# A change to a kernel

A Trainium2 kernel in raw Bass. Each change is traced through the code before it is run; then its result is given, and at the end why.

## The inputs

From the reference program:

~~~python
D_MODEL = 1024
BATCH = 1
SEQ = 128
DEPTH = 2
DEC_BATCH = 1
DEC_SEQ = 512
PAST_LEN = 128
GRID_W = 64
MLA_HEADS = 8
Q_LORA = 384
KV_LORA = 256
QK_NOPE = 64
QK_ROPE = 32
V_HEAD = 64
MLA_W = MLA_HEADS * V_HEAD
SOFTMAX_SCALE = (QK_NOPE + QK_ROPE) ** -0.5
ROPE_BASE = 10000.0
Q_BLOCK = 128
CONV_W = 256
CONV_K = 31
GMLP_W = 256
GMLP_GROUPS = 4
GMLP_CHUNK = 128
POOL_W = 256
POOL_WINDOWS = (2, 4, 8, 16)
POOL_GROUPS = 4
N_BRANCH = 4
D_FF = 2816
FFN_K = 3
NORM_EPS = 1e-6
OFF_KV = Q_LORA
OFF_CONV = OFF_KV + KV_LORA + QK_ROPE
OFF_GMLP = OFF_CONV + 2 * CONV_W
OFF_POOL = OFF_GMLP + 2 * GMLP_W
OFF_GATE = OFF_POOL + POOL_W
D_IN = OFF_GATE + N_BRANCH * D_MODEL
kernel_name = "hybrid_diffusion_parallel_mla_conv_gmlp_pool_step"
~~~

The reference program's inputs, by name, type and shape:

~~~text
x_prompt: float32 [1, 128, 1024]
x_sample: float32 [1, 512, 1024]
cache_ckv: float32 [1, 2, 128, 256]
cache_kpe: float32 [1, 2, 128, 32]
c: float32 [1, 1024]
c_ctx: float32 [1024]
ada_w: float32 [2, 1024, 6144]
ada_b: float32 [2, 6144]
pre_mix_g: float32 [2, 1024]
post_mix_g: float32 [2, 1024]
pre_ffn_g: float32 [2, 1024]
post_ffn_g: float32 [2, 1024]
w_in: float32 [2, 1024, 6048]
b_gate: float32 [2, 4096]
q_norm_g: float32 [2, 384]
w_q_b: float32 [2, 384, 768]
kv_norm_g: float32 [2, 256]
w_kv_b: float32 [2, 256, 1024]
w_o_mla: float32 [2, 512, 1024]
conv_dw: float32 [2, 31, 256]
conv_dw_b: float32 [2, 256]
conv_ln_g: float32 [2, 256]
conv_ln_b: float32 [2, 256]
w_conv_out: float32 [2, 256, 1024]
gmlp_ln_g: float32 [2, 256]
gmlp_ln_b: float32 [2, 256]
gmlp_ws: float32 [2, 4, 128, 128]
gmlp_bs: float32 [2, 4, 128]
w_gmlp_out: float32 [2, 256, 1024]
pool_w: float32 [2, 4, 64, 64]
pool_scale: float32 [2, 256]
w_pool_out: float32 [2, 256, 1024]
w_out: float32 [2, 1024, 1024]
ffn_up: float32 [2, 1024, 5632]
ffn_dw: float32 [2, 3, 5632]
ffn_dw_b: float32 [2, 5632]
ffn_down: float32 [2, 2816, 1024]
~~~

## The kernel

This version passes the check below. Parts that the changes do not touch are left out, as marked.

~~~python
from contextlib import ExitStack
import numpy as np
import concourse.bass as bass
from concourse import mybir
from concourse.alu_op_type import AluOpType as ALU
F32 = mybir.dt.float32
F32R = mybir.dt.float32r
I32 = mybir.dt.int32
ACT = mybir.ActivationFunctionType
AX = mybir.AxisListType
P = 128
DEPTH = 2
D_MODEL = 1024
DC = D_MODEL // P
SEQ, DEC_SEQ, PAST = 128, 512, 128
GRID_W = 64
HEADS, QK_NOPE, QK_ROPE, V_HEAD = 8, 64, 32, 64
QK = QK_NOPE + QK_ROPE
SOFTMAX_SCALE = QK ** -0.5
ROPE_BASE = 10000.0
Q_LORA, KV_LORA = 384, 256
QC, KVC = Q_LORA // P, KV_LORA // P
# ... lines 23 to 34 left out
SAMPLE0 = SEQ + 2
TOK = SAMPLE0 + DEC_SEQ + 2
HALF = TOK // 2
REGIONS = ((0, SEQ, 0), (SAMPLE0, DEC_SEQ, 1))
# ... lines 39 to 41 left out
NKEY = KEYS + SEQ
# ... lines 43 to 61 left out
ADA = 3 * DC
ADA_MIX, ADA_G = 2 * DC, DC
ADA_LOADS = 4
ADA_SLOTS, ADA_PARTS = 2, 3
# ... lines 66 to 68 left out
N_PAIRS = HEADS // 2
# ... lines 70 to 88 left out
SQ_HEAD, SQ_P1, SQ_OUT, SQ_GAP2, SQ_DOWN, SQ_LAYER = 0, 8, 13, 21, 29, 37
# ... lines 90 to 93 left out
PCOL, NPARAM = {}, 0
# ... lines 95 to 104 left out
def trunk_kernel(nc, x_in, cond_in, w_ada, w_lin, w_merge, w_pair, params_in, tables_in, ctx_ckv, ctx_kpe, const_in,
                 y_out, ckv_out, kpe_out):
    with ExitStack() as ctx:
# ... lines 108 to 121 left out
        ones = const[:, P:2 * P]
# ... lines 123 to 128 left out
        cond = sb("cond", 2 * DC, shape=[DC, 2])
# ... lines 130 to 141 left out
        def u(name, start, words, dt=F32, shape=None):
            assert start % 8 == 0 and start + words <= U_WORDS, (name, start + words, U_WORDS)
            return sb(name, words, dt, u0 + 4 * start, shape)
        yb = u("yb", 0, DC * TOK, shape=[DC, TOK])
        qa = u("qa", 0, QC * TOK, shape=[QC, TOK])
        ckv = u("ckv", 1936, KVC * NKEY, shape=[KVC, NKEY])
        v_pair = u("v_pair", 3472, NKEY, shape=[6, P])
        q_raw = u("q_raw", 4240, 2 * TOK, shape=[2, TOK])
        q_rot = u("q_rot", 5528, 2 * DEC_SEQ, shape=[2, DEC_SEQ])
        k_t = u("k_t", 6552, 2 * NKEY, shape=[2, NKEY])
        probs = u("probs", 8088, 2 * KEYS, shape=[2, KEYS])
        probs_t = u("probs_t", 9368, 5 * DEC_SEQ, shape=[5, DEC_SEQ])
        probs_tp = u("probs_tp", 11928, SEQ)
        diag_kv = u("diag_kv", 12056, NBLK * P, shape=[NBLK, P])
        kv_raw = u("kv_raw", 9368, KVC * TOK, shape=[KVC, TOK])
# ... lines 157 to 170 left out
        mg_hi = u("mg_hi", A_END, DC * TOK, F32R, shape=[DC, TOK])
        mg_lo = u("mg_lo", A_END + DC * TOK, DC * TOK, F32R, shape=[DC, TOK])
        E0 = A_END + 2 * DC * TOK
        sq = u("sq", E0, 2 * TOK, shape=[2, TOK])
# ... lines 175 to 180 stand in the diff
        gate_t = u("gate_t", E0, 4 * TOK, shape=[4, TOK])
        macc = u("macc", E0 + 4 * TOK, TOK)
        mtmp = u("mtmp", E0 + 3224, TOK)
        ws_t = u("ws_t", E0 + 3872, 4 * P)
        pw = u("pw", E0 + 4512, 10 * P)
# ... lines 186 to 190 left out
        ada_raw = u("ada_raw", E0 + 3872, ADA_SLOTS * D_MODEL, shape=[ADA_SLOTS, D_MODEL])
        ada_part = u("ada_part", E0 + 3872 + ADA_SLOTS * D_MODEL, ADA_PARTS * 2 * P, shape=[ADA_PARTS, 2, P])
        a_hi = u("a_hi", F0, 2 * TOK, F32R, shape=[2, TOK])
        a_lo = u("a_lo", F0 + 2 * TOK, 2 * TOK, F32R, shape=[2, TOK])
        ps = ctx.enter_context(nc.psum_tensor("ps", [P, 8, 512], F32))
        def pset(s):
            return ps[:, 2 * s:2 * s + 2, :]
        def halves(s, lo=0, hi=P):
            return ps[lo:hi, 2 * s:2 * s + 2, 0:HALF]
        def line(s, n, lo=0, hi=P):
            return pset(s).rearrange("p a b -> p (a b)")[lo:hi, 0:n]
        def region(s, g, lo=0, hi=P):
            return ps[lo:hi, 2 * s + g, 0:(SEQ, DEC_SEQ)[g]]
        def two(ap):
            return ap.rearrange("p (a b) -> p a b", a=2)
        def sem(name):
            return ctx.enter_context(nc.semaphore(name))
# ... lines 208 to 213 left out
        set_full = [sem(f"set_full{s}") for s in range(4)]
        set_empty = [sem(f"set_empty{s}") for s in range(4)]
        layer_free = sem("layer_free")
        par_loaded = sem("par_loaded")
# ... lines 218 to 223 stand in the diff
        conv1_done = sem("conv1_done")
        ctx_loaded = sem("ctx_loaded")
        pw_loaded = sem("pw_loaded")
        pw_used = sem("pw_used")
        halo_zero = sem("halo_zero")
        cond_tanh = sem("cond_tanh")
        cond_ready = sem("cond_ready")
# ... lines 231 to 250 left out
        q_part = sem("q_part")
# ... lines 252 to 274 left out
        def ring_round(L, phase, k):
            return L * RING_LAYER + (RING0[phase] + k)
        def set_use(L, phase, s, k):
# ... lines 278 to 283 stand in the diff
        @block.sync
        def _(sp):
            sp.dma_start(const[:, :], const_in).then_inc(const_in_place, 16)
            sp.dma_start(cond[:, :, :], cond_in).then_inc(const_in_place, 16)
# ... lines 288 to 295 left out
            with sp.Fori(0, DEPTH) as L:
# ... lines 297 to 301 left out
                sp.dma_start(ckv[:, :, DEC_SEQ:KEYS], ctx_ckv[bass.ds(L, 1)].rearrange("a p c n -> (a p) c n")).then_inc(ctx_loaded, 16)
                for hd in range(2):
                    sp.dma_start(k_t[QK_NOPE:QK, hd, DEC_SEQ:KEYS], ctx_kpe[bass.ds(L, 1)].rearrange("a p n -> (a p) n")).then_inc(ctx_loaded, 16)
                sp.dma_start(ws_t[:, :], tables_in[bass.ds(L, 1), :, 1024:1536].rearrange("a p n -> (a p) n")).then_inc(ws_loaded, 16)
                load_linear(L, "p1", 2, P1_BLOCKS // SLOTS - 2)
                for p in range(N_PAIRS):
                    sp.wait_ge(pw_used, L * N_PAIRS + (p + 1))
                    sp.dma_start(pw[:, :], w_pair[bass.ds(L * N_PAIRS + p, 1)].rearrange("a p n -> (a p) n")).then_inc(pw_loaded, 16)
                with sp.Fori(0, DC) as d:
                    at = 0
                    for b, n in enumerate(MERGE_SIZES):
# ... lines 313 to 325 left out
        def _(pool):
# ... lines 327 to 368 left out
        def _(pe):
            def begin(L, phase, s, k):
                pe.wait_ge(set_empty[s], set_use(L, phase, s, k + 1))
            def product(L, phase, r, s, blocks, rhs, k_wait=None):
                total = sum(n for _, _, n in blocks)
                k = 0
                for b, (slot, nth, n) in enumerate(blocks):
                    pe.wait_ge(w_split[slot], ring_round(L, phase, nth + 1) + r)
# ... lines 377 to 386 left out
                    last.then_inc(set_full[s] if b == len(blocks) - 1 else w_used[slot], 1)
            def h_part(k):
                return h_hi[:, k, :], h_lo[:, k, :]
            def first_group(L, phase, rhs, k_wait):
                for k in range(DC):
# ... lines 392 to 394 left out
                    for s in range(4):
# ... lines 396 to 400 left out
                        if k == DC - 1:
                            last.then_inc(set_full[s], 1)
                    if k < DC - 1:
                        last.then_inc(w_used[k % SLOTS], 1)
            def ada(n, part, s, at=0):
                pe.wait_ge(ada_summed, n)
                for g in range(2):
                    pe.matmul(ps[:, 2 * s, HALF + at + g:HALF + at + g + 1], ada_part[:, part, g, :], ones[:, 0:1], start=True, stop=True)
            def two_blocks(j):
                return [((2 * j) % SLOTS, 2 * j // SLOTS, TILES), ((2 * j + 1) % SLOTS, (2 * j + 1) // SLOTS, TILES)]
            def sum_over_partitions(L, phase, s, k, n, src=sq_sum):
                begin(L, phase, s, k)
                pe.wait_ge(sum_ready, n)
                for b in range(NBLK):
                    last = pe.matmul(ps[:, 2 * s, b:b + 1], src[:, BLOCK_COL[b]:BLOCK_COL[b] + P], ones[:, 0:1],
                                     start=True, stop=True)
                last.then_inc(set_full[s], 1)
            def spread(L, phase, s, k, n, src=diag):
                begin(L, phase, s, k)
                pe.wait_ge(diag_ready, n)
                pe.matmul(ps[:, 2 * s, 0:P], ones, src[:, 0, :], start=True, stop=True)
                pe.matmul(ps[:, 2 * s + 1, :], ones, src[:, 1:NBLK, :].rearrange("p a b -> p (a b)"),
                          start=True, stop=True).then_inc(set_full[s], 1)
# ... lines 424 to 426 left out
            def x_rms(L, phase, k, n_diag, sq0):
                begin(L, phase, 3, 0)
                pe.matmul(ps[:, 6, 0:NBLK], ident, zeros, start=True, stop=False)
                for c in range(DC):
                    pe.wait_ge(sq_ready, L * SQ_LAYER + (sq0 + c + 1))
                    for b in range(NBLK):
                        last = pe.matmul(ps[:, 6, b:b + 1], sq[:, c % 2, BLOCK_COL[b]:BLOCK_COL[b] + P], ones[:, 0:1],
                                         start=False, stop=(c == DC - 1 and b == NBLK - 1))
                    last.then_inc(sq_used if c < DC - 1 else set_full[3], 1)
                spread(L, phase, 1, k, n_diag + 1)
            pe.wait_ge(const_in_place, 32)
            pe.wait_ge(cond_ready, 1)
# ... lines 439 to 448 stand in the diff
                uses = [0, 0, 0, 0]
                def p1_tile(t):
                    s = P1_SET[t]
# ... lines 452 to 473 left out
                for b in range(NBLK):
                    s, bank = (0, b // 2) if b < 4 else (1, 0)
# ... lines 476 to 478 left out
                    for c in range(2):
                        last = pe.transpose(ps[:, 2 * s + bank, (b % 2) * 256 + c * P:(b % 2) * 256 + (c + 1) * P],
                                            br[:, c, BLOCK_COL[b]:BLOCK_COL[b] + P], ident)
                    if b >= 3:
                        last.then_inc(set_full[s], 1)
# ... lines 484 to 487 left out
                for c in range(2):
                    begin(L, "p1", c, uses[c])
                    uses[c] += 1
                    for b in range(NBLK):
                        for g in range(2):
                            out = ps[64 * g:64 * g + 64, 2 * c + min(b, 1), max(b - 1, 0) * P:max(b - 1, 0) * P + P]
                            last = pe.matmul(out, tok_major[:, b, c * P + 64 * g:c * P + 64 * g + 64],
                                             ws_t[:, (2 * c + g) * P:(2 * c + g + 1) * P], start=True, stop=True)
                    last.then_inc(set_full[c], 1)
                p1_tile(14)
                p1_tile(15)
# ... lines 499 to 518 stand in the diff
                    for b in range(6):
                        for k in range(KVC):
                            last = pe.matmul(ps[:, 2 + b // 4, (b % 4) * P:(b % 4 + 1) * P], ckv[:, k, b * P:(b + 1) * P],
                                             pw[:, (8 + k) * P:(9 + k) * P], start=(k == 0), stop=(k == KVC - 1))
                    last.then_inc(set_full[1], 1)
                def scores(p, i, use):
                    hd, j, s = i // 5, i % 5, i % 2
                    pe.wait_ge(set_empty[s], use(s, i // 2) + 1)
                    if j == 0:
                        pe.wait_ge(q_ready, (L * N_PAIRS + p) * 2 + (hd + 1))
                        pe.wait_ge((k_ready, k2_ready)[hd], L * N_PAIRS + p + 1)
                    if j < 4:
                        pe.matmul(ps[:, 2 * s, :], q_rot[0:QK, hd, j * P:(j + 1) * P], k_t[0:QK, hd, 0:DEC_SEQ],
                                  start=True, stop=True)
                        last = pe.matmul(ps[:, 2 * s + 1, 0:PAST], q_raw[0:QK, hd, SAMPLE0 + j * P:SAMPLE0 + (j + 1) * P],
                                         k_t[0:QK, hd, DEC_SEQ:KEYS], start=True, stop=True)
                    else:
                        last = pe.matmul(ps[:, 2 * s, 0:SEQ], q_raw[0:QK, hd, 0:SEQ], k_t[0:QK, hd, KEYS:NKEY],
                                         start=True, stop=True)
                    last.then_inc(set_full[s], 1)
                def transposes(p, i, use):
                    pe.wait_ge(set_empty[2], use(2, i) + 1)
                    pe.wait_ge(probs_ready, (L * N_PAIRS + p) * 10 + (i + 1))
                    for b in range(5 if i % 5 < 4 else 1):
                        last = pe.transpose(ps[:, 4 + b // 4, (b % 4) * P:(b % 4 + 1) * P], probs[:, i % 2, b * P:(b + 1) * P], ident)
                    last.then_inc(set_full[2], 1)
                def weighted(p, hd, use):
                    pe.wait_ge(set_empty[3], use(3, hd) + 1)
                    pe.wait_ge(pt_ready, (L * N_PAIRS + p) * 10 + 5 * (hd + 1))
                    if hd == 0:
                        pe.wait_ge(v_ready, L * N_PAIRS + p + 1)
                    vs = slice(hd * V_HEAD, (hd + 1) * V_HEAD)
                    for b in range(5):
                        pe.matmul(ps[0:V_HEAD, 7, :], v_pair[:, b, vs], probs_t[:, b, :], start=(b == 0), stop=(b == 4))
                    pe.matmul(ps[0:V_HEAD, 6, 0:SEQ], v_pair[:, 5, vs], probs_tp[:, :], start=True, stop=True).then_inc(set_full[3], 1)
                def pair(p, use, expand_next):
                    scores(p, 0, use)
                    scores(p, 1, use)
# ... lines 557 to 573 stand in the diff
                    pe.wait_ge(pool_ready, L * 2 + (c + 1))
                    w = tables[:, 768 + c * P:768 + (c + 1) * P]
                    for j in range(2):
                        last = pe.matmul(ps[:, 2 * (2 + c) + j, 0:HALF], w, br[:, 8 + c, j * HALF:(j + 1) * HALF], start=True, stop=True)
                    last.then_inc(set_full[2 + c], 1)
                with pe.Fori(0, N_PAIRS - 1) as p:
                    pair(p, lambda s, k: set_use(L, "pair", s, k) + p * PAIR_USES[s], True)
                pe.wait_ge(conv_done, L + 1)
                pe.wait_ge(conv1_done, L + 1)
                for b in range(NBLK):
                    s, bank = (0, b // 2) if b < 4 else (1, 0)
                    if b in (0, 4):
                        begin(L, "ln", s, 0)
                    at = 0 if b == 0 else SEQ + HALO + (b - 1) * P
                    for c in range(2):
                        last = pe.transpose(ps[:, 2 * s + bank, (b % 2) * 256 + c * P:(b % 2) * 256 + (c + 1) * P],
                                            conv_acc[:, c, at:at + P], ident)
                    if b >= 3:
                        last.then_inc(set_full[s], 1)
                pair(N_PAIRS - 1, lambda s, k: set_use(L, "lastpair", s, k), False)
                pe.wait_ge(conv_norm, L + 1)
                for c in range(2):
                    begin(L, "lnback", 2 + c, 0)
                    for b in range(NBLK):
                        last = pe.transpose(ps[:, 2 * (2 + c) + min(b, 1), max(b - 1, 0) * P:max(b - 1, 0) * P + P],
                                            conv_tok[:, b, c * P:(c + 1) * P], ident)
                    last.then_inc(set_full[2 + c], 1)
                with pe.Fori(0, DC) as d:
                    b0 = gate = 0
                    for s, half, branch in MERGE_PLAN:
# ... lines 604 to 606 left out
                        pe.wait_ge(set_empty[s], set_use(L, "merge", s, half + 1) + d * 2)
# ... lines 608 to 632 left out
                with pe.Fori(0, FFC // 2 - 1) as i:
                    for j in range(4):
                        pe.wait_ge(set_empty[j], set_use(L, "up", j, 2) + i)
# ... lines 636 to 639 left out
                def down_chunk(pass_, chunk, nth, slot, par_, start, stop):
                    pe.wait_ge(w_split[slot], ring_round(L, "down", 1) + nth)
                    pe.wait_ge(a_ready, L * (2 * FFC) + chunk + 1)
                    for s in range(4):
# ... lines 644 to 653 left out
                        if stop:
                            last.then_inc(set_full[s], 1)
                    if not stop:
                        last.then_inc(w_used[slot], 1)
# ... lines 658 to 668 left out
        def _(ac):
            def full(L, phase, s, k):
                ac.wait_ge(set_full[s], set_use(L, phase, s, k + 1))
# ... lines 672 to 674 left out
            def release_after_square(s, L, n, i=0):
                ac.wait_ge(sq_ready, L * SQ_LAYER + (n + 1) + i)
                ac.sem_inc(set_empty[s], 1)
# ... lines 678 to 699 left out
            ac.activation(cond_t[:, :, :], cond[:, :, :], ACT.Tanh, scale=0.5).then_inc(cond_tanh, 1)
            def load_ada(slot, L, n, i=0):
                row = L * (2 * ADA) + (ADA_MIX + n) + i
                ac.dma_start(ada_raw[:, slot, :], w_ada[bass.ds(row, 1)].rearrange("a p n -> (a p) n")).then_inc(ada_loaded[slot], 16)
            def keep_ada(s, dst, at=0):
                ac.activation(dst, ps[:, 2 * s, HALF + at:HALF + at + 2], ACT.Copy).then_inc(mod_ready, 1)
            def column(t, k):
                return t[:, bass.ds(k, 1), :].rearrange("p a b -> p (a b)")
            for i in range(ADA_LOADS):
                part = slice(i * ADA_MIX // ADA_LOADS, (i + 1) * ADA_MIX // ADA_LOADS)
                ac.dma_start(ada_pre[:, part, :], w_ada[part].rearrange("a p n -> p a n")).then_inc(ada_pre_loaded[i], 16)
            full(0, "head", 0, -1)
            ac.activation(mod[:, 0:ADA_MIX, :].rearrange("p a b -> p (a b)"), ps[:, 0, 0:2 * ADA_MIX], ACT.Copy).then_inc(mod_ready, 1)
            ac.wait_ge(mod_ready, 1)
            ac.sem_inc(mod_ready, ADA_MIX - 1)
            ac.sem_inc(set_empty[0], 1)
            ac.sem_inc(layer_free, 1)
            with ac.Fori(0, DEPTH) as L:
# ... lines 718 to 726 left out
                for t in range(QC + KVC):
                    s = tile_done(t)
                    dst = qa[:, t, :] if t < QC else kv_raw[:, t - QC, :]
                    ac.activation(two(dst), halves(s), ACT.Copy).then_inc(p1_copied, 1)
                    square(two(sq[:, t % 2, :]), halves(s), L, SQ_P1 + t, t == 0)
                    release_after_square(s, L, SQ_P1 + t)
                def copied(s):
                    ac.wait_ge(set_empty[s], set_use(L, "p1", s, uses[s] + 1))
                    ac.sem_inc(p1_copied, 1)
                s = tile_done(5)
                ac.activation(two(kpe_raw[64:P, :]), halves(s, 64, P), ACT.Copy).then_inc(set_empty[s], 1)
                copied(s)
                for c in range(2):
                    s = tile_done(6 + c)
                    ac.activation(two(br[:, c, :]), halves(s), ACT.Gelu).then_inc(set_empty[s], 1)
                    ac.wait_ge(set_empty[s], set_use(L, "p1", s, uses[s] + 1))
# ... lines 743 to 745 left out
                for c in range(2):
                    s = tile_done(8 + c)
                    ac.activation(two(br[:, 6 + c, :]), halves(s), ACT.Gelu).then_inc(set_empty[s], 1)
                for c in range(2):
                    s = tile_done(10 + 3 * c)
                    ac.activation(two(br[:, 2 + c, :]), halves(s), ACT.Tanh, scale=0.5).then_inc(set_empty[s], 1)
                    s = tile_done(11 + 3 * c)
                    ac.activation(two(br[:, 4 + c, :]), halves(s), ACT.Copy).then_inc(set_empty[s], 1)
# ... lines 754 to 756 left out
                    p0, in_first = 2 * EDGE + SEQ, HALF - SAMPLE0
                    ac.activation(pool_x[:, EDGE:EDGE + SEQ], ps[:, 2 * s, 0:SEQ], ACT.Copy)
                    ac.activation(pool_x[:, p0:p0 + in_first], ps[:, 2 * s, SAMPLE0:HALF], ACT.Copy)
                    ac.activation(pool_x[:, p0 + in_first:p0 + DEC_SEQ], ps[:, 2 * s + 1, 0:DEC_SEQ - in_first], ACT.Copy)\
                        .then_inc(set_empty[s], 1)
                    copied(s)
                assert uses == [4, 4, 6, 6], uses
# ... lines 764 to 781 stand in the diff
                    ac.sem_inc(pw_used, 1)
                def exp_item(p, i, use):
                    n, s, keys = (L * N_PAIRS + p) * 10 + (i + 1), i % 2, KEYS if i % 5 < 4 else SEQ
# ... lines 785 to 789 left out
                def copy_item(p, i, use):
                    j = i % 5
                    ac.wait_ge(set_full[2], use(2, i) + 1)
                    if i == 0:
                        ac.wait_ge(attn_ready, (L * N_PAIRS + p) * 2 + 1)
                    if i == 5:
                        ac.wait_ge(set_full[3], use(3, 0) + 1)
                    if j < 4:
                        ac.activation(probs_t[:, :, j * P:(j + 1) * P], line(2, KEYS).rearrange("p (a b) -> p a b", a=5),
                                      ACT.Copy).then_inc(pt_ready, 1)
                    else:
                        ac.activation(probs_tp[:, :], line(2, SEQ), ACT.Copy).then_inc(pt_ready, 1)
                    ac.wait_ge(pt_ready, (L * N_PAIRS + p) * 10 + (i + 1))
                    ac.sem_inc(set_empty[2], 1)
                def pair(p, use, expand_next):
                    for i in range(11):
                        if i < 10:
# ... lines 807 to 815 stand in the diff
                        .then_inc(set_empty[2 + c], 1)
                with ac.Fori(0, N_PAIRS - 1) as p:
                    pair(p, lambda s, k: set_use(L, "pair", s, k) + p * PAIR_USES[s], True)
                pair(N_PAIRS - 1, lambda s, k: set_use(L, "lastpair", s, k), False)
                def convolution_branch():
                    for c in range(2):
                        full(L, "lnback", 2 + c, 0)
                        for c0, m, g in REGIONS:
                            last = ac.activation(br[:, 4 + c, c0:c0 + m], region(2 + c, g), ACT.Identity,
                                                 scale=par[:, PCOL["conv_ln_g"] + c:PCOL["conv_ln_g"] + c + 1],
                                                 bias=par[:, PCOL["conv_ln_b"] + c:PCOL["conv_ln_b"] + c + 1])
                        last.then_inc(set_empty[2 + c], 1)
                        ac.wait_ge(set_empty[2 + c], set_use(L, "lnback", 2 + c, 2))
                        for c0, m, g in REGIONS:
                            last = ac.activation(hx[:, c, c0:c0 + m], br[:, 4 + c, c0:c0 + m], ACT.Tanh, scale=0.5)
# ... lines 831 to 835 left out
                for n, c in enumerate(SPLIT_ORDER):
# ... lines 837 to 839 left out
                    ac.activation(br_hi[:, c, :], br[:, c, :], ACT.Copy).then_inc(br_part, 1)
                ac.wait_ge(br_ready, (L + 1) * 10)
                with ac.Fori(0, DC) as d:
                    for b, (s, k) in enumerate((s, k) for s, k, branch in MERGE_PLAN if branch is None):
                        ac.wait_ge(set_full[s], set_use(L, "merge", s, k + 1) + d * 2)
# ... lines 845 to 850 left out
                        ac.activation(two(gate_t[:, b, :]), halves(s), ACT.Tanh, scale=0.5, bias=half_gate[:, bass.ds(d + BRANCHES[b] * DC, 1)])\
# ... lines 852 to 855 left out
                    ac.activation(chunk(mg_hi, d), macc[:, :], ACT.Copy, scale=0.5).then_inc(mg_part, 1)
                ac.wait_ge(mg_ready, (L + 1) * DC)
                for i in range(2):
                    for j in range(4):
                        full(L, "out", j, i)
                        if i or j == 3:
                            ac.sem_inc(w_used[(2 * j + 1) % SLOTS], 1)
# ... lines 863 to 871 stand in the diff
                    for j in range(4):
                        q = j // 2
                        ac.wait_ge(set_full[j], set_use(L, "up", j, 1) + i)
# ... lines 875 to 882 left out
                        ac.activation(two(up_x[:, j, 2:2 + TOK]), halves(j), ACT.Copy).then_inc(up_copied, 1)
                        ac.wait_ge(up_copied, L * (2 * FFC) + (j + 1) + i * 4)
                        ac.sem_inc(set_empty[j], 1)
                        if j % 2 == 1:
# ... lines 887 to 890 left out
                            ac.activation(up_t[:, q, :], up_y[:, 2 * q, :], ACT.Tanh, scale=0.5).then_inc(up_tanh, 1)
                def hi_part(n, k, i=0):
# ... lines 893 to 897 left out
                    ac.activation(a_hi[:, n % 2, :], src, ACT.Copy).then_inc(a_part, 1)
# ... lines 899 to 902 left out
                def outputs(q):
                    for s in range(4):
                        full(L, "down", s, q)
                        if s == 3:
# ... lines 907 to 915 stand in the diff
                        hi_part(n0, 0)
                        outputs(0)
                        hi_part(n0 + 1, 1)
# ... lines 919 to 925 left out
        def _(dv):
            def full(L, phase, s, k):
                dv.wait_ge(set_full[s], set_use(L, phase, s, k + 1))
            def chunk(t, k):
                return t[:, bass.ds(k, 1), :].rearrange("p a b -> p (a b)")
            def add_square(sums, b, L, n, i=0):
                dv.wait_ge(sq_ready, L * SQ_LAYER + (n + 1) + i)
                dv.tensor_tensor(sums[:, :], sums[:, :], sq[:, b, :], ALU.add).then_inc(sq_used, 1)
                dv.drain()
            def inverse_root(src, scale):
                dv.tensor_scalar(var_e, src, scale, EPS, ALU.mult, ALU.add)
                dv.drain()
                dv.tensor_scalar(rstd.bitcast(I32), var_e.bitcast(I32), -0.5, 1597463007.0, ALU.mult, ALU.add)
                dv.drain()
                for _ in range(3):
                    dv.tensor_tensor(nw_a, rstd, rstd, ALU.mult)
                    dv.drain()
                    dv.scalar_tensor_tensor(out=nw_b, in0=nw_a, scalar=-0.5, in1=var_e, op0=ALU.mult, op1=ALU.mult)
                    dv.drain()
                    dv.scalar_tensor_tensor(out=rstd, in0=nw_b, scalar=1.5, in1=rstd, op0=ALU.add, op1=ALU.mult)
                    dv.drain()
            def diagonals(dst):
                dv.tensor_tensor(dst[:, :, :], ident[:, None, :].broadcast_to([P, NBLK, P]),
                                 rstd[:, :, None].broadcast_to([P, NBLK, P]), ALU.mult).then_inc(diag_ready, 1)
            def rms(L, phase, s, k, width, dst):
                full(L, phase, s, k)
# ... lines 952 to 971 stand in the diff
                dv.drain()
                g = par[:, PCOL[post_g]:PCOL[post_g] + DC, None].broadcast_to([P, DC, 2])
                dv.tensor_tensor(mod_g[:, :, :], mod[:, tile:tile + ADA_G, :], g, ALU.mult)
                dv.drain()
            def update_x(L, phase, n_inv):
                rms(L, phase, 1, 0, D_MODEL, diag)
                dv.wait_ge(inv_ready, n_inv)
                for c in range(DC + 1):
                    if c < DC:
                        for c0, m, g in REGIONS:
                            dv.scalar_tensor_tensor(out=yb[:, c, c0:c0 + m], in0=yb[:, c, c0:c0 + m], scalar=mod_g[:, c, g:g + 1],
                                                    in1=inv_rms[:, c0:c0 + m], op0=ALU.mult, op1=ALU.mult)
                    if 1 <= c <= DC:
                        for c0, m, g in REGIONS:
                            last = dv.tensor_tensor(x[:, c - 1, c0:c0 + m], x[:, c - 1, c0:c0 + m], yb[:, c - 1, c0:c0 + m], ALU.add)
                        last.then_inc(x_new, 1)
                    dv.drain()
            def next_h(L, phase, n, n_inv, n_mod, tile, ada_tile, pre_g):
                if phase == "head":
                    dv.wait_ge(par_loaded, (L + 1) * 32)
                    dv.tensor_scalar(half_gate[:, :], par[:, PCOL["b_gate"]:PCOL["b_gate"] + 4 * DC], 0.5, None, ALU.mult)
                dv.wait_ge(mod_ready, n_mod)
                m = mod[:, tile:tile + ADA_MIX, :]
                bias = par[:, PCOL["ada_b"] + ada_tile:PCOL["ada_b"] + ada_tile + ADA_MIX, None].broadcast_to([P, ADA_MIX, 2])
                dv.tensor_tensor(m, m, bias, ALU.add)
                dv.drain()
                g = par[:, PCOL[pre_g]:PCOL[pre_g] + DC, None].broadcast_to([P, DC, 2])
                dv.scalar_tensor_tensor(out=mod_a[:, :, :], in0=mod[:, tile + DC:tile + 2 * DC, :], scalar=1.0, in1=g, op0=ALU.add, op1=ALU.mult)
# ... lines 1000 to 1019 left out
            def layernorm(L, phase, k, dst):
                def src(b):
                    return ps[:, b // 2, (b % 2) * 256:(b % 2) * 256 + 256]
# ... lines 1023 to 1031 left out
                for b in range(NBLK):
                    dv.tensor_scalar(dst[:, b, :], src(b), mean_var[:, b, 0:1], rstd[:, b:b + 1], ALU.subtract, ALU.mult)
# ... lines 1034 to 1036 left out
            def rotate(dst, pe_rows, swapped_rows):
                dv.scalar_tensor_tensor(out=hx[64:96, 0, 0:DEC_SEQ], in0=pe_rows, scalar=1.0, in1=rope[64:96, :], op0=ALU.mult, op1=ALU.mult)
                dv.scalar_tensor_tensor(out=hx[64:96, 1, 0:DEC_SEQ], in0=swapped_rows, scalar=1.0, in1=rope[96:P, :], op0=ALU.mult, op1=ALU.mult)
                dv.drain()
                return dv.tensor_tensor(dst, hx[64:96, 0, 0:DEC_SEQ], hx[64:96, 1, 0:DEC_SEQ], ALU.add)
# ... lines 1042 to 1045 left out
            for c in (SEQ, TOK - 2):
                dv.memset(h_hi[:, :, c:c + 2].bitcast(F32), 0.0)
                dv.memset(h_lo[:, :, c:c + 2].bitcast(F32), 0.0)
            dv.wait_ge(cond_tanh, 1)
            dv.tensor_scalar(cond_t[:, :, :], cond_t[:, :, :], 0.5, 0.5, ALU.mult, ALU.add)
            dv.drain()
# ... lines 1052 to 1057 stand in the diff
                dv.memset(sq_sum_kv[:, :], 0.0)
                dv.memset(pool_x[:, :], 0.0)
                dv.drain()
                dv.sem_inc(pool_x_free, 1)
                for c in range(QC):
                    add_square(sq_sum, c % 2, L, SQ_P1 + c)
                dv.sem_inc(sum_ready, 1)
                for c in range(KVC):
                    add_square(sq_sum_kv, (QC + c) % 2, L, SQ_P1 + QC + c)
                dv.sem_inc(sum_ready, 1)
                dv.wait_ge(p1_copied, L * 10 + 6)
                rotate(k_t[64:96, 0, 0:DEC_SEQ], kpe_raw[64:96, SAMPLE0:SAMPLE0 + DEC_SEQ], kpe_raw[96:P, SAMPLE0:SAMPLE0 + DEC_SEQ])
                for hd in range(2):
                    dv.tensor_copy(k_t[64:96, hd, KEYS:NKEY], kpe_raw[64:96, 0:SEQ])
                dv.drain()
                dv.tensor_copy(k_t[64:96, 1, 0:DEC_SEQ], k_t[64:96, 0, 0:DEC_SEQ])
# ... lines 1074 to 1077 left out
                for c in range(QC):
                    for c0, m, g in REGIONS:
                        dv.scalar_tensor_tensor(out=qa[:, c, c0:c0 + m], in0=qa[:, c, c0:c0 + m], scalar=par[:, PCOL["q_norm_g"] + c:PCOL["q_norm_g"] + c + 1],
                                                in1=region(0, g), op0=ALU.mult, op1=ALU.mult)
# ... lines 1082 to 1084 left out
                for c in range(KVC):
                    for c0, m, g in REGIONS:
                        to = 0 if g else KEYS
                        dv.scalar_tensor_tensor(out=ckv[:, c, to:to + m], in0=kv_raw[:, c, c0:c0 + m], scalar=par[:, PCOL["kv_norm_g"] + c:PCOL["kv_norm_g"] + c + 1],
# ... lines 1089 to 1156 left out
                def expand(p, use, k):
                    n = L * N_PAIRS + p
                    for hd in range(2):
                        dv.wait_ge(q_part, n * 2 + (hd + 1))
                        sample = slice(SAMPLE0, SAMPLE0 + DEC_SEQ)
                        rotate(q_rot[64:96, hd, :], q_raw[64:96, hd, sample], q_raw[96:P, hd, sample])
                        dv.drain()
                        dv.sem_inc(q_ready, 1)
                    dv.wait_ge(set_full[0], use(0, k + 1) + 1)
                    dv.tensor_copy(k_t[0:QK_NOPE, 1, :], line(0, NKEY, 64, P)).then_inc(k2_ready, 1)
                    dv.wait_ge(k2_ready, n + 1)
                    dv.wait_ge(k_ready, n + 1)
                    dv.sem_inc(set_empty[0], 1)
                def max_item(p, i, use):
                    s, keys = i % 2, KEYS if i % 5 < 4 else SEQ
                    dv.wait_ge(set_full[s], use(s, i // 2) + 1)
                    dv.tensor_reduce(neg_max[:, s:s + 1], line(s, keys), AX.X, ALU.max, negate=True).then_inc(max_ready, 1)
                def normalise_item(p, i):
                    s, keys = i % 2, KEYS if i % 5 < 4 else SEQ
                    dv.wait_ge(exp_ready, (L * N_PAIRS + p) * 10 + (i + 1))
                    dv.reciprocal(inv_sum[:, s:s + 1], exp_sum[:, s:s + 1])
                    dv.drain()
                    dv.tensor_scalar(probs[:, s, 0:keys], probs[:, s, 0:keys], inv_sum[:, s:s + 1], None, ALU.mult).then_inc(probs_ready, 1)
                def head_out(p, hd, use):
                    dv.wait_ge(set_full[3], use(3, hd) + 1)
# ... lines 1182 to 1191 left out
                def pair(p, use, expand_next):
# ... lines 1193 to 1227 left out
                def merge_step(d, last_step=False):
                    for b, (s, k) in enumerate((s, k) for s, k, branch in MERGE_PLAN if branch is not None):
                        if b == 1:
                            ada(1, ada_use(L, 1, 1) + d, 1)
                        elif b == 2:
                            ada(0, ada_use(L, 0, 2) + d * 2, 2)
                        dv.wait_ge(set_full[s], set_use(L, "merge", s, k + 1) + d * 2)
# ... lines 1235 to 1237 left out
                        dv.scalar_tensor_tensor(out=two(dst[:, :]), in0=two(gate_t[:, b, :]), scalar=1.0, in1=halves(s),
                                                op0=ALU.add, op1=ALU.mult).then_inc(set_empty[s], 1)
                        dv.drain()
                        if b:
                            last = dv.tensor_tensor(macc[:, :], macc[:, :], mtmp[:, :], ALU.add)
# ... lines 1243 to 1246 left out
                    dv.scalar_tensor_tensor(out=chunk(mg_lo, d), in0=macc[:, :], scalar=0.5, in1=chunk(mg_hi, d),
                                            op0=ALU.mult, op1=ALU.subtract).then_inc(mg_ready, 1)
                    dv.drain()
                    if not last_step:
                        ada(0, ada_use(L, 0, 3) + d * 2, 0)
                with dv.Fori(0, DC - 1) as d:
                    merge_step(d)
                merge_step(DC - 1, last_step=True)
                dv.memset(sq_sum[:, :], 0.0)
                dv.drain()
                for i in range(2):
# ... lines 1258 to 1265 stand in the diff
                update_x(L, "gap2", L * NINV + 2)
                next_h(L, "gap2", L * 2 + 1, L * NINV + 3, mods(L, ADA), MOD_FFN, ADA, "pre_ffn_g")
                for j in range(4):
                    dv.memset(up_x[:, j, 0:2], 0.0)
                    dv.memset(up_x[:, j, 2 + TOK:4 + TOK], 0.0)
# ... lines 1271 to 1278 stand in the diff
                            return par[:, i * 4 + at:i * 4 + at + 1] if isinstance(i, int) else par[:, bass.ds(i * 4 + at, 1)]
                        if last_step and q == 1:
                            lo_part(0, 0)
                            lo_part(1, 1)
                        dv.wait_ge(up_copied, L * (2 * FFC) + (2 * q + 2) + i * 4)
                        for v in range(2):
                            j = 2 * q + v
                            dv.tensor_scalar(up_y[:, j, :], up_x[:, j, 2:2 + TOK], col("ffn_dw", v, 1), col("ffn_dw_b", v), ALU.mult, ALU.add)
                        for tap in (0, 2):
                            dv.drain()
                            for v in range(2):
                                j = 2 * q + v
                                last = dv.scalar_tensor_tensor(out=up_y[:, j, :], in0=up_x[:, j, 1 + tap:1 + tap + TOK], scalar=col("ffn_dw", v, tap),
                                                               in1=up_y[:, j, :], op0=ALU.mult, op1=ALU.add)
# ... lines 1293 to 1295 left out
                        dv.scalar_tensor_tensor(out=up_t[:, q, :], in0=up_t[:, q, :], scalar=1.0, in1=up_y[:, 2 * q, :], op0=ALU.add, op1=ALU.mult)
                        dv.drain()
                        dst = act[:, 2 * i + q, :] if isinstance(i, int) else chunk(act, i * 2 + q)
                        dv.scalar_tensor_tensor(out=dst, in0=up_t[:, q, :], scalar=0.5, in1=up_y[:, 2 * q + 1, :],
                                                op0=ALU.mult, op1=ALU.mult).then_inc(act_ready, 1)
# ... lines 1301 to 1312 left out
                for q in range(2):
# ... lines 1314 to 1323 left out
                    for n in range(SLOTS):
                        if q == 0:
                            slot, half = n // 2, n % 2
# ... lines 1327 to 1332 left out
def _tiles(w, cols):
    n_l, k, _ = w.shape
    t = np.stack([w[:, :, c:c + P] for c in cols], 1)
    return t.reshape(n_l, len(cols), k // P, P, P).transpose(0, 1, 3, 2, 4)
def _blocks(t):
    n_l, n, _, k, _ = t.shape
# ... lines 1339 to 1368 left out
def kernel(**inputs):
# ... lines 1370 to 1388 left out
    ada = _tiles(a["ada_w"], range(0, 6 * D_MODEL, P))
# ... lines 1390 to 1393 left out
    ada = ada.reshape(ld, 2 * ADA, P, D_MODEL)
    parts = [ada[0, :ADA_MIX]]
    for n in range(ld):
        after = ada[n + 1, :ADA_MIX] if n + 1 < ld else np.zeros_like(ada[0, :ADA_MIX])
# ... lines 1398 to 1436 left out
    for name, shape in (("y", (DC, P, TOK)), ("ckv", (ld, P, KVC, SEQ)), ("kpe", (ld, QK_ROPE, SEQ))):
# ... lines 1438 to 1446 left out
~~~

## The check

Each version is built for the chip and then run in the instruction-level simulator with its race detector on. The run must end, and the outputs must be finite and agree with the reference within bounds. A version can fail by a data race, a semaphore race, a deadlock, NaN or inf, wrong values, a read of memory that it has not written, or a refusal by the build. The simulator fills memory that was never written with NaN and refuses most reads of bytes that still belong to an earlier tile. The race detector takes semaphore waits and drains, with what follows from them, as order. Queue order serves between TensorE's matmuls and transposes, except in the row-tile case below; on another engine it does not order a compute instruction's write after an earlier compute instruction's read, whatever the distance. It also counts as data races, when nothing orders them, two engines on one PSUM bank and 32-partition quadrant, reads included; two matmuls from different row tiles of one tiling mode into one bank and quadrant; and two Pool instructions in which different Q7 cores both read or both write the same 16 partitions, the cores being counted from each operand's start partition. A wait on an engine's compute instruction covers its earlier compute instructions. Most reads of SBUF or PSUM bytes last written under another tensor's name are refused, padding included.

## Change 1, to the kernel above

~~~diff
--- before.py
+++ after.py
@@ -175,6 +175,7 @@
         sq_sum = u("sq_sum", E0 + 2 * TOK, TOK)
         inv_rms = u("inv_rms", E0 + 2 * TOK, TOK)
         ada_pre = u("ada_pre", 0, ADA_MIX * D_MODEL, shape=[ADA_MIX, D_MODEL])
+        ada_pre_part = u("ada_pre_part", ADA_MIX * D_MODEL, ADA_MIX * P, shape=[ADA_MIX // 2, 2, P])
         conv_tmp = u("conv_tmp", E0, 656)
         hx = u("hx", E0 + 1936, 2 * TOK, shape=[2, TOK])
         diag = u("diag", E0 + 3224, NBLK * P, shape=[NBLK, P])
@@ -218,6 +219,7 @@
         ws_loaded = sem("ws_loaded")
         ada_loaded = [sem(f"ada_loaded{s}") for s in range(ADA_SLOTS)]
         ada_pre_loaded = [sem(f"ada_pre_loaded{i}") for i in range(ADA_LOADS)]
+        ada_pre_summed = sem("ada_pre_summed")
         inv_ready = sem("inv_ready")
         ada_summed = sem("ada_summed")
         mod_ready = sem("mod_ready")
@@ -278,6 +280,9 @@
             return L * SET_LAYER[s] + (SET_PRE[s] + SET0[phase][s] + k)
         def ada_use(L, slot, k):
             return L * ADA_LAYER[slot] + k
+        def pre_tiles(i):
+            t = range(i * ADA_MIX // ADA_LOADS, (i + 1) * ADA_MIX // ADA_LOADS)
+            return t[0::2], t[1::2]
         def mods(L, k):
             return L * (2 * ADA) + (ADA_MIX + k)
         block = ctx.enter_context(nc.Block())
@@ -439,10 +444,16 @@
             pe.wait_ge(set_empty[0], 1)
             for i in range(ADA_LOADS):
                 pe.wait_ge(ada_pre_loaded[i], 16)
-                for t in range(i * ADA_MIX // ADA_LOADS, (i + 1) * ADA_MIX // ADA_LOADS):
+                for t in pre_tiles(i)[0]:
                     for k in range(DC):
                         last = pe.matmul(ps[:, 0, 2 * t:2 * t + 2], ada_pre[:, t, k * P:(k + 1) * P], cond[:, k, :],
                                          start=(k == 0), stop=(k == DC - 1))
+            for i in range(ADA_LOADS):
+                for t in pre_tiles(i)[1]:
+                    n = t // 2
+                    pe.wait_ge(ada_pre_summed, n + 1)
+                    for g in range(2):
+                        last = pe.matmul(ps[:, 0, 2 * t + g:2 * t + g + 1], ada_pre_part[:, n, g, :], ones[:, 0:1], start=True, stop=True)
             last.then_inc(set_full[0], 1)
             with pe.Fori(0, DEPTH) as L:
                 x_rms(L, "head", 0, L * NDIAG, SQ_HEAD)
@@ -499,20 +510,21 @@
                 assert tuple(uses) == (6, 6, 6, 6), uses
                 pe.wait_ge(qkv_ready, L + 1)
                 pe.wait_ge(ctx_loaded, (L + 1) * 48)
-                def expand_qk(phase, p, use, k0, k1):
-                    pe.wait_ge(pw_loaded, (L * N_PAIRS + p + 1) * 16)
-                    for hd in range(2):
-                        pe.wait_ge(set_empty[hd], use(hd, (k0, k1)[hd]) + 1)
-                        for g, (c0, n, _) in enumerate(REGIONS):
-                            for k in range(QC):
-                                last = pe.matmul(ps[:, 2 * hd + g, 0:n], pw[:, (3 * hd + k) * P:(3 * hd + k + 1) * P],
-                                                 qa[:, k, c0:c0 + n], start=(k == 0), stop=(k == QC - 1))
-                        last.then_inc(set_full[hd], 1)
-                    pe.wait_ge(set_empty[0], use(0, k0 + 1) + 1)
+                def expand_q(p, hd, use, k):
+                    if hd == 0:
+                        pe.wait_ge(pw_loaded, (L * N_PAIRS + p + 1) * 16)
+                    pe.wait_ge(set_empty[hd], use(hd, k) + 1)
+                    for g, (c0, n, _) in enumerate(REGIONS):
+                        for c in range(QC):
+                            last = pe.matmul(ps[:, 2 * hd + g, 0:n], pw[:, (3 * hd + c) * P:(3 * hd + c + 1) * P],
+                                             qa[:, c, c0:c0 + n], start=(c == 0), stop=(c == QC - 1))
+                    last.then_inc(set_full[hd], 1)
+                def expand_k(use, k):
+                    pe.wait_ge(set_empty[0], use(0, k) + 1)
                     for bank, (c0, n) in enumerate(((0, 512), (512, NKEY - 512))):
-                        for k in range(KVC):
-                            last = pe.matmul(ps[:, bank, 0:n], pw[:, (6 + k) * P:(7 + k) * P], ckv[:, k, c0:c0 + n],
-                                             start=(k == 0), stop=(k == KVC - 1))
+                        for c in range(KVC):
+                            last = pe.matmul(ps[:, bank, 0:n], pw[:, (6 + c) * P:(7 + c) * P], ckv[:, c, c0:c0 + n],
+                                             start=(c == 0), stop=(c == KVC - 1))
                     last.then_inc(set_full[0], 1)
                 def expand_v(use, k1):
                     pe.wait_ge(set_empty[1], use(1, k1) + 1)
@@ -557,17 +569,21 @@
                     for i in range(10):
                         if i + 2 < 10:
                             scores(p, i + 2, use)
+                        elif expand_next:
+                            expand_q(p + 1, i - 8, use, 5)
                         transposes(p, i, use)
                         if i == 5:
                             weighted(p, 0, use)
                     if expand_next:
-                        expand_qk("pair", p + 1, use, 5, 5)
+                        expand_k(use, 6)
                     weighted(p, 1, use)
                     if expand_next:
                         expand_v(use, 6)
                 def first_use(s, k):
                     return set_use(L, "expand", s, k)
-                expand_qk("expand", 0, first_use, 0, 0)
+                for hd in range(2):
+                    expand_q(0, hd, first_use, 0)
+                expand_k(first_use, 1)
                 expand_v(first_use, 1)
                 for c in range(2):
                     begin(L, "expand", 2 + c, 0)
@@ -764,18 +780,19 @@
                 ac.wait_ge(qkv_ready, L + 1)
                 ac.dma_start(ckv_out[bass.ds(L, 1)].rearrange("a p c n -> (a p) c n"), ckv[:, :, KEYS:NKEY]).then_inc(qkv_out, 16)
                 ac.dma_start(kpe_out[bass.ds(L, 1)].rearrange("a p n -> (a p) n"), k_t[QK_NOPE:QK, 0, KEYS:NKEY]).then_inc(qkv_out, 16)
-                def expand(p, use, k):
+                def expanded_q(p, hd, use, k):
                     n = L * N_PAIRS + p
-                    for hd in range(2):
-                        ac.wait_ge(set_full[hd], use(hd, k) + 1)
-                        ac.activation(q_raw[:, hd, 0:SEQ], region(hd, 0), ACT.Copy, scale=SOFTMAX_SCALE)
-                        ac.activation(q_raw[:, hd, SAMPLE0:SAMPLE0 + DEC_SEQ], region(hd, 1), ACT.Copy, scale=SOFTMAX_SCALE)
-                        ac.activation(q_rot[0:QK_NOPE, hd, :], region(hd, 1, 0, QK_NOPE), ACT.Copy, scale=SOFTMAX_SCALE).then_inc(q_part, 1)
-                        ac.wait_ge(q_part, n * 2 + (hd + 1))
-                        ac.sem_inc(set_empty[hd], 1)
-                    ac.wait_ge(set_full[0], use(0, k + 1) + 1)
+                    ac.wait_ge(set_full[hd], use(hd, k) + 1)
+                    ac.activation(q_raw[:, hd, 0:SEQ], region(hd, 0), ACT.Copy, scale=SOFTMAX_SCALE)
+                    ac.activation(q_raw[:, hd, SAMPLE0:SAMPLE0 + DEC_SEQ], region(hd, 1), ACT.Copy, scale=SOFTMAX_SCALE)
+                    ac.activation(q_rot[0:QK_NOPE, hd, :], region(hd, 1, 0, QK_NOPE), ACT.Copy, scale=SOFTMAX_SCALE).then_inc(q_part, 1)
+                    ac.wait_ge(q_part, n * 2 + (hd + 1))
+                    ac.sem_inc(set_empty[hd], 1)
+                def expanded_kv(p, use, k):
+                    n = L * N_PAIRS + p
+                    ac.wait_ge(set_full[0], use(0, k) + 1)
                     ac.activation(k_t[0:QK_NOPE, 0, :], line(0, NKEY, 0, QK_NOPE), ACT.Copy).then_inc(k_ready, 1)
-                    ac.wait_ge(set_full[1], use(1, k + 1) + 1)
+                    ac.wait_ge(set_full[1], use(1, k) + 1)
                     ac.activation(v_pair[:, :, :].rearrange("p a b -> p (a b)"), line(1, NKEY), ACT.Copy).then_inc(v_ready, 1)
                     ac.wait_ge(v_ready, n + 1)
                     ac.sem_inc(set_empty[1], 1)
@@ -807,9 +824,15 @@
                             exp_item(p, i, use)
                         if i >= 1:
                             copy_item(p, i - 1, use)
+                        if i >= 9 and expand_next:
+                            expanded_q(p + 1, i - 9, use, 5)
                     if expand_next:
-                        expand(p + 1, use, 5)
-                expand(0, lambda s, k: set_use(L, "expand", s, k), 0)
+                        expanded_kv(p + 1, use, 6)
+                def first_use(s, k):
+                    return set_use(L, "expand", s, k)
+                for hd in range(2):
+                    expanded_q(0, hd, first_use, 0)
+                expanded_kv(0, first_use, 1)
                 for c in range(2):
                     full(L, "expand", 2 + c, 0)
                     ac.activation(two(br[:, 8 + c, :]), halves(2 + c), ACT.Copy, scale=par[:, PCOL["pool_scale"] + c:PCOL["pool_scale"] + c + 1])\
@@ -863,9 +886,8 @@
                         if i == 1 and j >= 2:
                             load_ada(j - 2, L, ADA + j)
                             keep_ada(j, mod[:, FFC + j - 2, :])
-                        ac.activation(two(yb[:, i * 4 + j, :]), halves(j), ACT.Copy)
                         square(two(sq[:, j % 2, :]), halves(j), L, SQ_OUT + 4 * i + j, False)
-                        release_after_square(j, L, SQ_OUT + 4 * i + j)
+                        ac.activation(two(yb[:, i * 4 + j, :]), halves(j), ACT.Copy).then_inc(set_empty[j], 1)
                 keep_inv_rms(L, "gap2", 2, 0, L * NINV + 2)
                 next_h(L, "gap2", 1, SQ_GAP2, L * 2 + 1, L * NINV + 3)
                 def up_step(i, first=False, last=False):
@@ -907,9 +929,8 @@
                             ac.sem_inc(w_used[((q + 1) * FFC - 1) % SLOTS], 1)
                         if q == 1 and s < 2:
                             keep_ada(s, mod[:, s, :])
-                        ac.activation(two(yb[:, 4 * q + s, :]), halves(s), ACT.Copy)
                         square(two(sq[:, s % 2, :]), halves(s), L, SQ_DOWN + 4 * q + s, q == 0 and s == 0)
-                        release_after_square(s, L, SQ_DOWN + 4 * q + s)
+                        ac.activation(two(yb[:, 4 * q + s, :]), halves(s), ACT.Copy).then_inc(set_empty[s], 1)
                 for q in range(2):
                     n0 = q * FFC
                     if q == 1:
@@ -952,20 +973,27 @@
                 inverse_root(ps[:, 2 * s, 0:NBLK], 1.0 / width)
                 dv.sem_inc(set_empty[s], 1)
                 diagonals(dst)
+            def sum_tiles(tiles, signal, chunks=(0, DC)):
+                for k in range(*chunks):
+                    for w, acc in tiles:
+                        for g in range(2):
+                            if k == 0:
+                                last = dv.tensor_scalar(acc[:, g, :], w[:, k * P:(k + 1) * P], cond[:, k, g:g + 1], None, ALU.mult)
+                            else:
+                                last = dv.scalar_tensor_tensor(out=acc[:, g, :], in0=w[:, k * P:(k + 1) * P], scalar=cond[:, k, g:g + 1],
+                                                               in1=acc[:, g, :], op0=ALU.mult, op1=ALU.add)
+                        if k == DC - 1:
+                            last.then_inc(signal, 1)
+                    if k < DC - 1:
+                        dv.drain()
             def ada(slot, use, part, chunks=(0, DC)):
                 if chunks[0] == 0:
                     dv.wait_ge(ada_loaded[slot], use * 16)
-                for k in range(*chunks):
-                    for g in range(2):
-                        w, acc = ada_raw[:, slot, k * P:(k + 1) * P], ada_part[:, part, g, :]
-                        if k == 0:
-                            dv.tensor_scalar(acc, w, cond[:, k, g:g + 1], None, ALU.mult)
-                        else:
-                            last = dv.scalar_tensor_tensor(out=acc, in0=w, scalar=cond[:, k, g:g + 1], in1=acc, op0=ALU.mult, op1=ALU.add)
-                    if k < DC - 1:
-                        dv.drain()
-                if chunks[1] == DC:
-                    last.then_inc(ada_summed, 1)
+                sum_tiles([(ada_raw[:, slot, :], ada_part[:, part, :, :])], ada_summed, chunks)
+            def both_slots(use):
+                for slot in range(2):
+                    dv.wait_ge(ada_loaded[slot], use(slot) * 16)
+                sum_tiles([(ada_raw[:, slot, :], ada_part[:, slot, :, :]) for slot in range(2)], ada_summed)
             def output_gain(tile, ada_tile, post_g):
                 bias = par[:, PCOL["ada_b"] + ada_tile:PCOL["ada_b"] + ada_tile + ADA_G, None].broadcast_to([P, ADA_G, 2])
                 dv.tensor_tensor(mod[:, tile:tile + ADA_G, :], mod[:, tile:tile + ADA_G, :], bias, ALU.add)
@@ -1052,6 +1080,9 @@
             dv.tensor_tensor(cond[:, :, :], cond[:, :, :], cond_t[:, :, :], ALU.mult).then_inc(cond_ready, 1)
             dv.wait_ge(x_loaded, 16 * DC)
             dv.sem_inc(x_new, DC)
+            for i in range(ADA_LOADS):
+                dv.wait_ge(ada_pre_loaded[i], 16)
+                sum_tiles([(ada_pre[:, t, :], ada_pre_part[:, t // 2, :, :]) for t in pre_tiles(i)[1]], ada_pre_summed)
             with dv.Fori(0, DEPTH) as L:
                 next_h(L, "head", L * 2, L * NINV + 1, mods(L, 0), MOD_MIX, 0, "pre_mix_g")
                 dv.memset(sq_sum[:, :], 0.0)
@@ -1258,8 +1289,7 @@
                     for j in range(4):
                         add_square(sq_sum, j % 2, L, SQ_OUT + 4 * i + j)
                     if i == 0:
-                        for slot in range(2):
-                            ada(slot, ada_use(L, slot, (2 * DC, DC)[slot] + 1), slot)
+                        both_slots(lambda slot: ada_use(L, slot, (2 * DC, DC)[slot] + 1))
                 dv.sem_inc(sum_ready, 1)
                 dv.wait_ge(mod_ready, mods(L, ADA))
                 output_gain(MOD_MIX_G, ADA_MIX, "post_mix_g")
@@ -1271,8 +1301,7 @@
                 dv.drain()
                 def up_step(i, last_step=False):
                     if not (isinstance(i, int) and i == 0):
-                        for slot in range(2):
-                            ada(slot, ada_use(L, slot, (2 * DC, DC)[slot] + 1) + i, slot)
+                        both_slots(lambda slot: ada_use(L, slot, (2 * DC, DC)[slot] + 1) + i)
                     for q in range(2):
                         def col(name, v, tap=0):
                             at = PCOL[name] + tap * 2 * FFC + 2 * q + v
~~~

### Trace

1. The hunks in order.
- `ada_pre_part`: words 16384 to 18432 of the U area, shape [8, 2, 128].
- `ada_pre_summed`: a new semaphore.
- `pre_tiles(i)`: splits four head tiles into even and odd.
- PE head: even tiles use the old matmuls. Odd tiles use two matmuls each from `ada_pre_part` against `ones`, PSUM bank 0.
- PE `expand_qk` becomes `expand_q` and `expand_k`. In `pair`, `expand_q` moves to i = 8 and 9. Sets 0 and 1, `pw`, `qa`.
- ACT `expand` becomes `expanded_q` (i = 9 and 10) and `expanded_kv`. Touches `q_raw`, `q_rot`, `k_t`, `v_pair`.
- ACT `out` and `outputs`: square now precedes the copy to `yb`, and the copy releases `set_empty`.
- DVE: `sum_tiles`, `both_slots` and a rewritten `ada`.
- DVE head: a new loop over `ada_pre` odd tiles, reading `cond`.
- DVE "out" and `up_step`: two `ada` calls become `both_slots`.

2. Arithmetic of the head tiles. ADA_MIX = 16, so i = 0 gives tiles 0..3, odd ones 1 and 3; i = 3 gives 13 and 15. `t // 2` runs 0..7 without gaps. DVE forms acc[p, g, m] as the sum over k of w[p, k·128+m]·cond[p, k, g]. PE contracts over p with a ones column into column `2 * t + g`. That equals the old accumulated product. The signal fires once per tile at k = 7, in order n = 0..7, and PE waits `n + 1`. The largest column is 31, inside the 32 that ACT copies.

3. Does `start=True` on an odd column destroy an even column? The Trainium skill's PSUM page says `first_mm` clears bits and not data. Every even group is finished by then, and each odd column is one matmul, so nothing accumulates afterward. This closes.

4. Does the `ada_pre_part` placement collide? `ada_pre` ends at 16384 and the new buffer starts there. DVE writes it under its own name at k = 0, before any read. Later U users are held behind `layer_free`, which ACT raises after `set_full[0]`; PE raises that after its last odd matmul. The full layout (A_END, U_WORDS) is left out, so the total cannot be formed. E0 is A_END + 10304, and `diag_kv` already ends at word 12696, which leaves room in the printed names.

5. The new DVE loop's operands. `w` comes from `ada_pre`, and `dv.wait_ge(ada_pre_loaded[i], 16)` covers the DMA. `acc` is followed by `dv.drain()` for each k < 7, so the k+1 read is ordered. The third operand is `cond[:, k, g:g + 1]`, a per-partition scalar. Its last writer is on the same engine:
`dv.tensor_tensor(cond[:, :, :], cond[:, :, :], cond_t[:, :, :], ALU.mult).then_inc(cond_ready, 1)`.
What orders that write before the read?

6. The hunk prints everything between the two: `dv.wait_ge(x_loaded, 16 * DC)`, `dv.sem_inc(x_new, DC)`, then `dv.wait_ge(ada_pre_loaded[i], 16)` and the first `tensor_scalar` with k = 0, g = 0. There is no `dv.drain()` and no DVE wait on `cond_ready`. The preceding `dv.drain()` stands before the `cond` product, not after it. No other DVE engine instruction lies between; the waits and `sem_inc` are sequencer work.

7. Could either wait imply that `cond` was written? `ada_pre_loaded` comes from `ac.dma_start(ada_pre...)`, issued on ACT after the Tanh, and none of the printed lines there waits on `cond_ready`. `x_loaded` comes from loads whose issue lines are left out; loading `x` does not need `cond`. PE waits on `cond_ready`, but DVE waits on nothing from PE before this loop. So on the printed lines no chain leads from the product back to DVE.

8. Does queue order suffice on VectorE? The Trainium skill's VectorE page says the pipeline flush does not make a same-engine read after write safe, and names a per-partition scalar operand as read stale. The kernel itself drains between dependent DVE operations, for example between the `cond_t` scale and the `cond` product, and between `dv.reciprocal(inv_sum...)` and its use. Before the change, DVE first read `cond` after the product in `ada`, deep in the layer, after many drains. The new loop is the first early reader of the product's result on DVE. This is an unordered write and read of `cond`.

9. The attention move. Set 0 carries scores i = 0, 2, 4, 6, 8 as uses 0..4, q as use 5, k as use 6; set 1 likewise with v as use 6. At PE i = 8, all ten scores have been issued, so `set_full` from `expand_q` covers the reads of the old `q_raw` and `q_rot`. ACT i = 9 does `exp_item(9)`, `copy_item(8)`, then hd 0; i = 10 does `copy_item(9)`, then hd 1. PE needs exp 8 and then exp 9 released, both earlier on ACT. No cycle appears. `pw_used` for pair p came after v of pair p, so `pw` holds pair p+1 when needed.

10. Square before copy. The copy's increment comes later on ACT than the square, and a wait on it covers the square's PSUM reads. Does `update_x` read `yb` too early, now that `sq_ready` no longer covers the copy? It waits `inv_ready`, which the ACT `keep_inv_rms` raises after all the copies. This closes.

11. `both_slots`: increments of `ada_summed` still come slot 0 first, then slot 1, at k = 7. Accumulators are parts 0 and 1, disjoint, with drains between k steps. Both `ada_loaded` counts match the old ones.

12. Weighing. Steps 9 to 11 close, and the head arithmetic is right. Step 6 leaves one write-read pair on `cond` with neither drain nor semaphore, on every schedule, at the first instruction of the new loop. The remaining doubt is the unseen issue of the `x` loads. The forecast is a data race on `cond` within VectorE.

Verdict before the run: it fails with a data race (chance of passing: 12 in 100).

### Result

The version failed with a data race.

~~~text
RaceCondition: Single-core race (core 0)
READ(cond_58) without proper synchronization with prior op WRITE(cond_58) which is DVE instruction #6, but this READ is only synchronized with DVE instructions through #5.
Prior Instruction I-6457 : DVE TensorTensor out=[dt.float32@cond_58_set:[[16, 128], [1, 16]]] in=[dt.float32@cond_58_set:[[16, 128], [1, 16]], dt.float32@cond_t_59_set:[[16, 128], [1, 16]]] op=AluOpType.mult  update:S[cond_ready]++1
Current Instruction I-6461 : DVE TensorScalarPtr wait:S[ada_pre_loaded0]>=16 out=[dt.float32@ada_pre_part_96_set:[[2048, 128], [1, 128]]] in=[dt.float32@ada_pre_95_set+1024:[[16384, 128], [1, 128]], dt.float32@cond_58_set:[[16, 128], [1, 1]]] op0=AluOpType.mult reverse0=False op1=AluOpType.bypass reverse1=False apply_transpose=False is_tensor_scalar_addr=False is_scalar_tensor_tensor=False is_tensor_tensor_scan=False negate_second_output=False 
~~~

## Trying a fix

Step 6 found this fault. The prior write, I-6457, is the `cond` product, DVE instruction #6; the read, I-6461, is the first `tensor_scalar` of `sum_tiles`, ordered only through #5. A repair has to supply a drain between the product and the new loop.

~~~diff
--- before.py
+++ after.py
@@ -1079,4 +1079,5 @@
             dv.drain()
             dv.tensor_tensor(cond[:, :, :], cond[:, :, :], cond_t[:, :, :], ALU.mult).then_inc(cond_ready, 1)
+            dv.drain()
             dv.wait_ge(x_loaded, 16 * DC)
             dv.sem_inc(x_new, DC)
~~~

The drain stands after the only write of `cond` by DVE and before its first read as a scalar operand, so every tile of the new loop reads it in order. It adds no semaphore count and no space. The remaining risk is a second fault that the first one hid: the place of `ada_pre_part` among left-out buffers, the reuse of `q_raw` and `q_rot` by the moved expansion, or the square placed before the copy to `yb`. Chance of passing: 77 in 100.

The patched version passed the check.

The run confirms that the drain orders the product before the new loop's reads, and no second fault shows in the simulator; the patched version was not run on a chip. The patch cures the fault and keeps the whole change. The drain adds one wait in the head, before the `x_loaded` wait. The fix section says that a repair has to supply a drain, which is too strict: a `dv.wait_ge(cond_ready, 1)` on DVE before the new loop would also order the product before the reads. That form was not run.

## Why change 1 failed

The deciding rule is in the check's statement: waits and drains make order, and the VectorE queue alone does not order a read after a write. The Trainium skill's VectorE page supports it for the chip, where a statistic used as the next operation's per-partition scalar was measured stale. A chip could therefore read old `cond` values; that is not run here.

Before the change the printed DVE reads of `cond` after the product stood in `ada`, called inside the layer loop behind `next_h` and its drains.

The trace in hindsight. The forecast was right, and steps 5 to 8 decided it. Step 7 left the `x` load lines open as unseen; the message settles that no wait covered the write.

Step 9 is right that `pw_used` for pair p came after v of pair p: ACT raises it at the end of `expanded_kv`, after the wait on `v_ready`. PE also waits on `pw_loaded` in `expand_q` before it reads `pw`. Step 4's remark that the printed names leave room does not follow: `diag_kv` ends at word 12696, `ada_pre_part` ends at word 18432, and `A_END` and `U_WORDS` are left out, so only the run settles the placement. Step 10 rests on `keep_inv_rms`, whose body is left out. The patched version keeps the buffer's placement, the attention move and the square order unchanged and passes, so those doubts are settled for the simulator.

To carry over. When a VectorE instruction reads what an earlier VectorE instruction wrote, as a tensor or as a per-partition scalar, look for a drain between the two or a wait that covers the write. Waits on DMAs that do not themselves follow the write do not order the two.
